# A change to a kernel

A Trainium2 kernel in raw Bass. Each change is traced through the code before it is run; then its result is given, and at the end why.

## The inputs

From the reference program:

~~~python
D_MODEL = 1024
BATCH = 1
SEQ = 128
DEPTH = 2
DEC_BATCH = 1
DEC_SEQ = 512
PAST_LEN = 128
GRID_W = 64
HY_W = 256
HY_ORDER = 2
N_BANDS = 8
POS_EMB = 1 + 2 * N_BANDS
FILT_HID = 64
N_HEADS = 8
Q_LORA = 256
KV_LORA = 128
NOPE_DIM = 64
ROPE_DIM = 32
V_DIM = 64
ROPE_BASE = 10000.0
Q_BLOCK = 128
FN_GROUPS = 4
FN_GROUP_W = 64
FN_W = FN_GROUPS * FN_GROUP_W
N_BRANCH = 3
D_FF = 2816
EPS = 1e-6
IN_COLS = 3 * HY_W + Q_LORA + KV_LORA + ROPE_DIM + FN_W + N_BRANCH * D_MODEL
kernel_name = 'hybrid_hyena_mla_fnet_diffusion_step'
_drawn_inputs = setup_inputs
def setup_inputs(seed: int = 0) -> dict:
    key = jax.random.key(seed)
    ks = jax.random.split(key, 32)
    f32 = jnp.float32
    def nrm(k, shape, scale=1.0):
        return jax.random.normal(k, shape, f32) * scale
    D = D_MODEL
    return {
        'x_prompt': nrm(ks[0], (BATCH, SEQ, D)),
        'x_sample': nrm(ks[1], (DEC_BATCH, DEC_SEQ, D)),
        'cache_ckv': nrm(ks[2], (DEC_BATCH, DEPTH, PAST_LEN, KV_LORA)),
        'cache_krope': nrm(ks[3], (DEC_BATCH, DEPTH, PAST_LEN, ROPE_DIM)),
        'c': nrm(ks[4], (DEC_BATCH, D)),
        'c_ctx': nrm(ks[5], (D,)),
        'w_ada': nrm(ks[6], (DEPTH, D, 9 * D), 0.5 * D ** -0.5),
        'b_ada': nrm(ks[7], (DEPTH, 9 * D), 0.01),
        'norm_g': 1.0 + nrm(ks[8], (DEPTH, 3, D), 0.05),
        'w_ffn_up': nrm(ks[9], (DEPTH, 2, D, 2 * D_FF), D ** -0.5),
        'w_ffn_down': nrm(ks[10], (DEPTH, 2, D_FF, D), D_FF ** -0.5),
        'w_in': nrm(ks[11], (DEPTH, D, IN_COLS), D ** -0.5),
        'hy_conv_w': nrm(ks[12], (DEPTH, 3, 3 * HY_W), 3 ** -0.5),
        'hy_conv_b': nrm(ks[13], (DEPTH, 3 * HY_W), 0.01),
        'hy_filt_w1': nrm(ks[14], (DEPTH, POS_EMB, FILT_HID), POS_EMB ** -0.5),
        'hy_filt_b1': nrm(ks[15], (DEPTH, FILT_HID), 0.1),
        'hy_filt_w2': nrm(ks[16], (DEPTH, FILT_HID, FILT_HID), FILT_HID ** -0.5),
        'hy_filt_b2': nrm(ks[17], (DEPTH, FILT_HID), 0.1),
        'hy_filt_w3': nrm(ks[18], (DEPTH, FILT_HID, 2 * HY_ORDER * HY_W), FILT_HID ** -0.5),
        'hy_skip': nrm(ks[19], (DEPTH, HY_ORDER, HY_W), 0.5),
        'w_hy_out': nrm(ks[20], (DEPTH, HY_W, D), HY_W ** -0.5),
        'q_norm_g': 1.0 + nrm(ks[21], (DEPTH, Q_LORA), 0.05),
        'w_qb': nrm(ks[22], (DEPTH, Q_LORA, N_HEADS * (NOPE_DIM + ROPE_DIM)), Q_LORA ** -0.5),
        'kv_norm_g': 1.0 + nrm(ks[23], (DEPTH, KV_LORA), 0.05),
        'w_kvb': nrm(ks[24], (DEPTH, KV_LORA, N_HEADS * (NOPE_DIM + V_DIM)), KV_LORA ** -0.5),
        'w_mla_o': nrm(ks[25], (DEPTH, N_HEADS * V_DIM, D), (N_HEADS * V_DIM) ** -0.5),
        'w_fnet': nrm(ks[26], (DEPTH, FN_W, D), FN_W ** -0.5),
        'w_out': nrm(ks[27], (DEPTH, D, D), D ** -0.5),
        'final_g': 1.0 + nrm(ks[28], (D,), 0.05),
    }
def setup_inputs(seed=0):
    import zlib
    import numpy as np
    out = dict(_drawn_inputs(seed))
    spreads = {}
    factors = {'cache_ckv': 8.0,
     'cache_krope': 8.0,
     'b_ada': 3.813,
     'hy_conv_b': 23.735,
     'hy_filt_b1': 6.957,
     'hy_filt_b2': 5.897,
     'q_norm_g': 8.0}
    for name, (base, spread) in spreads.items():
        noise = np.random.default_rng([zlib.crc32(name.encode()), seed]).standard_normal(out[name].shape)
        drawn = base * np.exp(spread * noise) if base else spread * noise
        out[name] = __import__('jax').numpy.asarray(drawn.astype(out[name].dtype))
    for name, factor in factors.items():
        out[name] = (out[name] * factor).astype(out[name].dtype)
    return out
~~~

## The kernel

This version passes the check below. Parts that the changes do not touch are left out, as marked.

~~~python
import math
from contextlib import ExitStack
from itertools import accumulate
import numpy as np
import concourse.bass as bass
import concourse.mybir as mybir
F32 = mybir.dt.float32
F32R = mybir.dt.float32r
ALU = mybir.AluOpType
ACT = mybir.ActivationFunctionType
AX = mybir.AxisListType
P = 128
D = 1024
KT = D // P
TL, TC = 512, 128
T = TL + TC
TH = T // 2
DEPTH = 2
PAST = 128
HYW = 256
NB = 8
FHID = 64
HEADS = 8
NOPE, ROPE, VD = 64, 32, 64
QK = NOPE + ROPE
KEYS = T + PAST
# ... lines 27 to 111 left out
        out.append([last.get(pos) for pos in at])
# ... lines 113 to 134 left out
FAST_GROUPS = [(0, 1), (2,), (5, 6), (3, 4)]
GROUP_OF = {b: n for n, bs in enumerate(FAST_GROUPS) for b in bs}
def arrivals():
    count, fast_count, out, fast_out = [0] * SLOTS, [[0] * SLOTS for _ in range(2)], [], {}
    for p, kind in enumerate(KINDS):
        if kind == "fast":
            g = FAST_OF[p]
            for half, bs in enumerate(FAST_HALVES):
                fast_count[half][g % SLOTS] += 16 * len(raw_spans(p, bs))
# ... lines 144 to 146 left out
        out.append(count[p % SLOTS])
    return out, fast_out
ARRIVED, FAST_ARRIVED = arrivals()
def products(n):
    order = []
    for q in range(n):
        if q == 0:
            order += [(0, "P1"), (0, "P2"), (0, "P5"), (0, "P6"), (1, "P1"), (0, "P7")]
        else:
            order += [(q, "P1")] * (q > 1) + [(q, "P2"), (q - 1, "P3"), (q, "P5"), (q, "P6"), (q - 1, "P4"), (q, "P7")]
    return order + [(n - 1, "P3"), (n - 1, "P4")]
PANEL_OF = {g: p for p, g in FAST_OF.items()}
# ... lines 159 to 161 left out
    _, at, q = PRODUCT_AT[g]
# ... lines 163 to 181 left out
def head_order():
    order = []
    for n in range(5 * HEADS + 2):
        if n < 5 * HEADS:
            if n % 10 == 0:
                for hd in (n // 5, n // 5 + 1):
                    order += [("Q", hd), ("F", 0)] + [("K", hd)] * (hd % 2 == 0) + [("QS", hd)] + [("F", 0)] * (hd == 0)
            order += [("S", n), ("F", 0)]
        if 1 <= n <= 5 * HEADS:
            order.append(("N", n - 1))
        if n >= 2:
# ... lines 193 to 200 stand in the diff
            panel = GATE_POS[fills // 8]
            first.setdefault(panel, at)
            done[panel] = at
            fills += 1
        elif what == "Q" and n % 2 == 0:
            first[HEAD_POS[n // 2]] = at
        elif what == "V":
            done[HEAD_POS[n]] = at
        elif what == "P":
            busy.append((order.index(("T", 5 * n + 3)), at))
    halves_at, ends = {}, {}
    for panel in range(HEADS_AT + 2, len(RING) + 2):
        at = done.get(panel - 3, -2) + ROUND_LAG
        for step in ("R", "R2", "L", "L2"):
# ... lines 215 to 220 left out
            assert at < first.get(panel, len(order) + 9)
            halves_at.setdefault(min(at, len(order) - 1), []).append((step, panel))
            at += HALF_LAG
    fills = HYENA_FILLS
    for at, (what, n) in enumerate(order):
        out.append((what, fills if what == "F" else n))
# ... lines 227 to 235 left out
def first_order():
    orders = [(l, o) for l in range(DEPTH) for o in range(2)]
# ... lines 238 to 242 left out
    ahead = [[("chain",)] + ada + at(0, "max") + ada, ada + at(1, "max") + [("add", 1)] + ada * 2, ada + at(2, "max") + [("add", 3)] + ada * 2]
    behind = [[("add", 0), ("small",), ("signs",)], [("add", 2)], ada]
# ... lines 245 to 257 left out
class Due:
    def __init__(self, start=()):
        self.n = dict(start)
    def __call__(self, sem, k=1):
        self.n[sem.name] = self.n.get(sem.name, 0) + k
        return self.n[sem.name]
    def now(self, sem):
        return self(sem, 0)
def program(nc, x, w_ada, w_up, w_down, w_mix, w_qkv, w_gate, w_proj, w_out, tables, small, cst_in, cvec, feats, par,
            w_first, fpar_in, c_cols, y_out, ckv_out, krope_out):
    ctx = ExitStack()
    with ctx:
        def sem(name):
            return ctx.enter_context(nc.semaphore(name))
        base = (nc.sbuf_base + 63) // 64 * 64
        def place(at, *specs):
            out = []
            for name, shape, dt in specs:
                out.append(nc.alloc_sbuf_tensor_at(name, shape, dt, offset=at))
                at += 4 * int(np.prod(shape[1:]))
                at = (at + 31) // 32 * 32
            return out, at
        (h, raw, whi), at = place(base, ("h", [P, KT, T], F32), ("raw", [P, SLOTS, PANEL], F32), ("whi", [P, SLOTS, PANEL], F32R))
        (wlo,), _ = place(base + 4 * KT * T, ("wlo", [P, SLOTS, PANEL], F32R))
        SM0 = at
# ... lines 283 to 291 left out
        (xh, xl), at = place(X0, ("x_hi", [P, 8, T], F32R), ("x_lo", [P, 8, T], F32R))
# ... lines 293 to 299 left out
        (ab2,), _ = place(ADAW, ("start_abs_taps2", [P, 5, HYW], F32))
        (w3b, fpar), _ = place(ADAW, ("start_w3", [P, 4 * HYW], F32), ("filter_params", [P, NFP], F32))
        (early, pieces), _ = place(N0, ("w_ada_early", [P, 4, D], F32), ("w_ada_rows", [P, KT, 4 * P], F32))
        (ab1, hid21), _ = place(N0 + 4 * 8 * D, ("start_abs_taps1", [P, 5, HYW], F32), ("start_filter_hidden1", [P, T], F32))
        (tb0, sd0, smraw), _ = place(
            X0, ("start_tables", [P, 2, 4, 2 * P], F32), ("start_taps", [P, 2, 5, 2 * HYW], F32), ("small_raw", [P, NSM], F32))
        (fqp,), _ = place(X0 + 4 * (16 * P + 20 * HYW + NSM), ("freq_pairs", [P, 2, 2, 2 * HYW], F32))
        (mz0, mz20, mk0, mr0), _ = place(
            W0, ("start_sin_h", [P, T], F32), ("start_sin_z", [P, T], F32), ("start_sin_k", [P, T], F32), ("start_sin_r", [P, T], F32))
        (asd0,), _ = place(N0 + 4 * 4 * D + 4 * 4 * P, ("start_taps_abs", [P, 5, 2 * HYW], F32))
        ada_rows = pieces[0:2, 0, :]
        (sq1, fqo), _ = place(W0, ("squares1", [P, T], F32), ("freq_out", [P, 2, 2 * HYW], F32))
        (hid20, ab0), _ = place(base + 4 * KT * T + 4 * (2 * SLOTS - 1) * PANEL,
                                ("start_filter_hidden", [P, T], F32), ("start_abs_taps0", [P, 5, HYW], F32))
        (ft0,), _ = place(base + 4 * KT * T + 4 * (2 * SLOTS - 1) * PANEL + 4 * T, ("start_features", [P, T], F32))
        (qa, kvr, krr), A0 = place(W0, ("q_low", [P, 2, T], F32), ("kv_low", [P, T], F32), ("k_rope_h2", [P, T], F32))
        (qnh, qnl), _ = place(W0, ("qn_hi", [P, 2, T], F32R), ("qn_lo", [P, 2, T], F32R))
# ... lines 317 to 321 left out
        XT = 4 * T
        XL = X0 + 8 * XT
        (fnh,), _ = place(X0, ("fnet_in_hi", [P, 2, T], F32R))
        (fah,), _ = place(X0 + 2 * XT, ("fnet_mid_hi", [P, 5, 512], F32R))
        (fal,), _ = place(XL + 2 * XT, ("fnet_mid_lo", [P, 5, 512], F32R))
        (fnl,), _ = place(XL, ("fnet_in_lo", [P, 2, T], F32R))
        (fq,), _ = place(base + 4 * 10 * HYW, ("filter_freq", [P, 5, 2 * HYW], F32))
        (uh, ul, art), _ = place(base, ("u_hi", [P, 5, HYW], F32R), ("u_lo", [P, 5, HYW], F32R), ("att_scaled", [P, 3, T], F32))
        (more,), _ = place(W0 + 4 * 4 * T, ("raw_more", [P, (RAW_RING - 4 * SLOTS) * BLK], F32))
        (wlo_more,), _ = place(W0 + 4 * 4 * T, ("wlo_more", [P, (RAW_RING - 4 * SLOTS) * BLK], F32R))
        nraw, _ = place(N0 + 4 * KT * T, ("n_sum_raw", [P, KT, T], F32))
        nraw, SUM = nraw[0], 4 * 4 * TH
        sum_at = [(X0 + 6 * XT, XL + 6 * XT), (SM0, SM0 + SUM), (SM0 + 2 * SUM, PR0)]
        sum_hi = [place(a, (f"n_sum_hi{i}", [P, 4, TH], F32R))[0][0][:, :, :] for i, (a, _) in enumerate(sum_at)] + [nh[:, 0:4, TH:T]]
        sum_lo = [place(b, (f"n_sum_lo{i}", [P, 4, TH], F32R))[0][0][:, :, :] for i, (_, b) in enumerate(sum_at)] + [nl[:, 0:4, TH:T]]
        sum_raw = [place(b, (f"n_sum_raw{i}", [P, 4, TH], F32))[0][0][:, :, :] for i, (_, b) in enumerate(sum_at)] + [nraw[:, 0:4, TH:T]]
        sum_tmp, _ = place(SM0, ("n_sum_tmp", [P, 4, TH], F32))
        (yh,), _ = place(X0 + 2 * XT, ("spec_hi", [P, 10, HYW], F32R))
        (yl,), _ = place(XL + 2 * XT, ("spec_lo", [P, 10, HYW], F32R))
        (asq_q,), _ = place(X0 + 6 * XT, ("att_sq_q", [P, 2, T], F32))
# ... lines 342 to 348 stand in the diff
        (qh,), _ = place(X0 + 6 * XT, ("q_hi", [P, 2, T], F32R))
        (ql,), _ = place(XL + 6 * XT, ("q_lo", [P, 2, T], F32R))
        gate_out, _ = place(CS0, ("gate_out0", [P, T], F32), ("gate_out1", [P, T], F32))
        (pch, pcl), _ = place(PR0 + 4000, ("ctx_probs_hi", [P, TC], F32R), ("ctx_probs_lo", [P, TC], F32R))
        khs, kls = (kh, kh1), (kl, kl1)
        assert max(end1, end3, end4) <= nc.sbuf_usable_end
        (gb, yc, prod), _ = place(W0, ("gates", [P, 3, 3, T], F32), ("mixed", [P, 2, T], F32), ("branch", [P, T], F32))
        tps = ctx.enter_context(nc.psum_tensor("tile_psum", [P, 2, 2, 512], F32))
        mps = ctx.enter_context(nc.psum_tensor("misc_psum", [P, 2, 2, 512], F32))
        def flat(ps, s):
            return ps[:, s].rearrange("p a b -> p (a b)")
        def halves(ap):
            return ap.rearrange("p (a b) -> p a b", a=2)
        def cst(name):
            return cs_t[:, CST[name][0]:CST[name][1]]
        def prm(name, a=0, b=None):
            lo, hi = PAR[name]
            return pr[:, lo + a:(hi if b is None else lo + b)]
# ... lines 367 to 374 left out
        raw_flat, hi_flat, lo_flat = [x_[:, :, :].rearrange("p s c -> p (s c)") for x_ in (raw, whi, wlo)]
# ... lines 376 to 380 left out
            return ring(lo_flat, wlo_more, r, n)
        def hi_at(h, n=1):
            return hi_flat[:, h * BLK:(h + n) * BLK]
        def probs(n):
            return prm("w3", 0, T) if n % 3 == 2 else pm[:, n % 3, :]
        def scores(s, qt):
# ... lines 387 to 398 stand in the diff
        tile_done = [sem(f"tile_done{s}") for s in range(2)]
        tile_free = [sem(f"tile_free{s}") for s in range(2)]
        misc_done = [sem(f"misc_done{s}") for s in range(2)]
        misc_free = [sem(f"misc_free{s}") for s in range(2)]
        dve_own = sem("dve_own")
        consts_in, small_in, par_in, fpar_arrived = sem("constants_in"), sem("small_in"), [sem(f"params_in{l}") for l in range(DEPTH)], sem("filter_params_in")
# ... lines 405 to 425 left out
        u_split, op_hi, z_new, z_split, y_done = sem("u_split"), sem("operand_hi"), sem("z_new"), sem("z_split"), sem("y_done")
# ... lines 427 to 485 left out
        def _(pe):
# ... lines 487 to 511 left out
            def mm3(outs, w, xs, first, last):
                for n, (a, b) in enumerate(((0, 0), (0, 1), (1, 0))):
                    for o, x_ in zip(outs, xs):
                        ins = pe.matmul(o, w[a], x_[b], start=first and n == 0, stop=last and n == 2)
                return ins
# ... lines 517 to 525 left out
            def all_read(frees):
                for f in frees:
                    pe.wait_ge(f, due.now(f) + 1)
            def xs_of(hi, lo, k):
                return [(hi[:, k, j * TH:(j + 1) * TH], lo[:, k, j * TH:(j + 1) * TH]) for j in range(2)]
            def gemm(p, b0, hi, lo, k0, n, each=None, low=False):
# ... lines 532 to 543 left out
                ins.then_inc(t.done, 1)
# ... lines 545 to 553 left out
            def coming(sem, n):
                now = due.now(sem)
                due(sem, n)
                return lambda k: (sem, now + (k + 1))
            held, norms_open = {}, {}
            def pair(i, j, n, hi, lo, each=None, mid=None):
# ... lines 560 to 577 left out
                ins.then_inc(t.done, 1)
# ... lines 579 to 586 left out
            def spread(j):
# ... lines 588 to 592 left out
                ins.then_inc(m.done, 1)
            def from_norm():
                now = due.now(n_ready)
# ... lines 596 to 609 left out
            def ffn(opened=False):
                coming_n = from_norm()
                for c, n in enumerate(CHUNKS):
                    steps = walk(n, first=c == 0)
                    now = due.now(hid_ready)
# ... lines 615 to 678 left out
            def fast_ffn(last_chunk=3):
                coming_n = from_norm()
                for c, n in enumerate(FAST_CHUNKS):
                    now = due.now(hid_ready)
# ... lines 683 to 702 left out
                    def rest():
# ... lines 704 to 712 left out
                        ins.then_inc(t.done, 1)
# ... lines 714 to 735 left out
            def mlp(n, l=0):
# ... lines 737 to 740 left out
                else:
                    if l == 0:
                        pe.wait_ge(sin_out, 1)
                    rows = slice(l * FHID, (l + 1) * FHID)
# ... lines 745 to 754 left out
            def l1_norms(l, o):
# ... lines 756 to 764 left out
                ins.then_inc(m.done, 1)
            def first_filter(l, o, f):
# ... lines 767 to 783 left out
                ins.then_inc(m.done, 1)
            mlp(0)
            rows = taken(slots.tile())
# ... lines 787 to 795 left out
            row_products(1).then_inc(rows.done, 1)
            def turn_rows():
                pe.wait_ge(rows.free, rows.free_at)
# ... lines 799 to 816 left out
            for l in range(DEPTH):
# ... lines 818 to 856 left out
                def to_channels_lo(p, part, ts, w_of):
                    panel_lo(p)
                    for c in range(2):
# ... lines 860 to 863 left out
                        if part == 1:
                            ins.then_inc(t.done, 1)
# ... lines 866 to 869 left out
                def channels(t):
# ... lines 871 to 875 left out
                    ins.then_inc(m.done, 1)
# ... lines 877 to 893 left out
                def to_freq(o, f, m, ps, hi, lo, cols):
# ... lines 895 to 908 left out
                    ins.then_inc(m.done, 1)
# ... lines 910 to 927 left out
                def low_sums():
# ... lines 929 to 935 left out
                    ins.then_inc(m.done, 1)
# ... lines 937 to 969 left out
                keys, vals, turned = [None] * HEADS, None, None
                for what, n in HEAD_ORDER:
                    h_, qt = n // 5, n % 5
                    if what == "Q":
# ... lines 974 to 978 left out
                        for k in range(2):
                            ins = mm3([mps[:, t.s, j, 0:TH] for j in range(2)], blk(s, 2 * (n % 2) + k),
                                      xs_of(qnh, qnl, k), k == 0, k == 1)
                        ins.then_inc(t.done, 1)
                    elif what == "K":
                        keys[n] = keys[n + 1] = m = taken(slots.misc())
                        ks = [slice(0, KEYS // 2), slice(KEYS // 2, KEYS)]
                        mm3([mps[:, m.s, j, 0:KEYS // 2] for j in range(2)], blk(s, 4),
                            [(ckh[:, j], ckl[:, j]) for j in ks], True, True).then_inc(m.done, 1)
                    elif what == "V":
                        s = panel0 + HEAD_POS[n]
                        vals = m = taken(slots.misc())
                        for kt in range(6):
                            kk = slice(kt * P, (kt + 1) * P)
                            ins = mm3([mps[:, m.s, kt // 3, (kt % 3) * P:(kt % 3 + 1) * P]], (ckh[:, kk], ckl[:, kk]),
                                      [blk(s, 5)], True, True)
                        ins.then_inc(m.done, 1)
                        freed[s] = (m.done, m.done_at)
                    elif what == "S":
                        if qt == 0:
                            if h_ % 2:
                                pe.wait_ge(keys_turned, l + 1)
                            pe.wait_ge(keys[h_].free, keys[h_].free_at)
                            pe.wait_ge(q_split, due(q_split))
                        m = misc()
                        kh_, kl_ = [x_[ROWS[h_ % 2], :] for x_ in (khs[h_ % 2], kls[h_ % 2])]
                        w = [x_[ROWS[h_ % 2], h_ % 2, qt * P:(qt + 1) * P] for x_ in (qh, ql)]
                        if qt < 4:
                            own = [slice(TC + j * TH, TC + (j + 1) * TH) for j in range(2)]
                            ins = mm3([mps[:, m, j, 0:TH] for j in range(2)], w, [(kh_[:, kk], kl_[:, kk]) for kk in own], True, True)
                        else:
                            ins = mm3([mps[:, m, 0, 0:P]], w, [(kh_[:, 0:TC], kl_[:, 0:TC])], True, True)
                        ins.then_inc(misc_done[m], 1)
                    elif what == "T":
                        turned = t = taken(slots.head_tile())
                        pe.wait_ge(prob_ready, due(prob_ready))
                        for kt in range(5 if qt < 4 else 1):
                            ins = pe.transpose(flat(tps, t.s)[:, kt * P:(kt + 1) * P], probs(n)[:, kt * P:(kt + 1) * P], ident)
                        ins.then_inc(t.done, 1)
                    elif what == "P":
# ... lines 1019 to 1032 stand in the diff
                        p = panel_hi()
                    for _, k0, n in PROJECTIONS:
                        if m == 0 and k0 == 6:
                            pe.wait_ge(x_back, due(x_back, 32))
                        gemm(p, m % 2 * KT + {2: 0, 6: 4, 0: 6}[k0], xh, xl, k0, n, None, m % 2 == 0 and k0 == 2)
                n_coming = coming(n_ready, KT)
# ... lines 1039 to 1046 left out
        def _(sp):
            due = Due()
            at, tiles_in = [0], [0]
            def ada_load(n):
                for _ in range(n):
# ... lines 1052 to 1059 left out
                    elif t < ADA_EARLY:
# ... lines 1061 to 1066 left out
            def load(src):
# ... lines 1068 to 1072 left out
                if KINDS[p] == "fast":
                    g = FAST_OF[p]
                    for half, bs in enumerate(FAST_HALVES):
                        for each in releases([RAW_BEFORE[p][b] for b in bs]):
# ... lines 1077 to 1079 left out
                        for b, r, n in raw_spans(p, bs):
                            c0 = (2 * half + b - bs[0]) * BLK
# ... lines 1082 to 1142 left out
        def _(pool):
# ... lines 1144 to 1154 left out
            for p, kind in enumerate(KINDS):
# ... lines 1156 to 1161 left out
                if p in PROJ_AT:
# ... lines 1163 to 1166 left out
                    for c in range(3 * KT):
                        if c == 3 * KT - 4:
                            pool.wait_ge(q_split, 1 + HEADS * (l + 1))
                            gates_kept(0)
                            pool.dma_start(gb[:, 0], g_keep[0]).then_inc(g_in[0], 16)
                        if c == 3 * KT - 1:
                            pool.wait_ge(prob_in, 5 * HEADS * (l + 1))
                            for hl, x_ in enumerate((xh, xl)):
                                pool.dma_start(x_[:, 6:8, :].bitcast(F32), x_keep[hl]).then_inc(x_back, 16)
# ... lines 1176 to 1193 left out
        def _(act):
# ... lines 1195 to 1226 left out
            def seen(slot):
                act.wait_ge(slot.done, slot.done_at)
# ... lines 1229 to 1235 left out
            def square(m, t=None):
                if t is not None:
                    act.wait_ge(t.free, t.free_at)
                act.activation(sq[:, :], h[:, m, :], ACT.Square).then_inc(sq_out, 1)
            def root(out, width, m, ready):
                act.activation(halves(out), mps[:, m.s, :, 0:TH], ACT.Sqrt, bias=eps, scale=1.0 / width).then_inc(ready, 1)
# ... lines 1242 to 1257 left out
            def squares_of(i, j):
                t = slots.tile()
                act.wait_ge(t.free, t.free_at)
                act.wait_ge(sq_used, due.now(sq_used))
# ... lines 1262 to 1289 left out
            def ffn(norm, last):
                for c, n in enumerate(CHUNKS):
                    for i, j in walk(n, first=c == 0):
# ... lines 1293 to 1295 left out
                        act.wait_ge(t.free, t.free_at)
                        act.activation(xh[:, i, tok], hf[:, i % 2, tok], ACT.Copy).then_inc(hid_hi, 1)
# ... lines 1298 to 1308 left out
            def split_hi(out, src, ready=op_hi):
                act.activation(out, src, ACT.Copy).then_inc(ready, 1)
            fast = [0]
            def fast_group(g, n):
                p, bs = PANEL_OF[g], FAST_GROUPS[n]
# ... lines 1314 to 1325 left out
            def keep_u2(g):
                act.wait_ge(product, product_at(g, "P6"))
                act.activation(hf[:, g % 2, 0:TH], mps[:, 0, g % 2, 0:TH], ACT.Copy).then_inc(u2_kept, 1)
            def keep_p1(g):
# ... lines 1330 to 1332 left out
                act.activation(sg[:, g % 2, 0:TH], mps[:, 0, g % 2, 0:TH], ACT.Copy).then_inc(p1_kept, 1)
            def keep_p5(g):
                act.wait_ge(product, product_at(g, "P5"))
                act.activation(hf[:, g % 2, TH:T], mps[:, 1, g % 2, 0:TH], ACT.Copy).then_inc(p5_kept, 1)
# ... lines 1337 to 1339 left out
            def fast_up(n):
                g0 = fast[0]
                fast[0] += n
                def hidden_hi(q, tok=slice(0, T)):
                    act.wait_ge(both_hidden, due(both_hidden))
                    act.activation(xh[:, q, tok], hf[:, (g0 + q) % 2, tok], ACT.Copy).then_inc(hid_hi, 1)
# ... lines 1346 to 1369 left out
            def sum_to_hi(i):
                act.wait_ge(n_sums, due(n_sums))
                act.activation(sum_hi[i], sum_raw[i], ACT.Copy).then_inc(n_sum_hi, 1)
            def fast_ffn(norm, last, before_last):
                for c, n in enumerate(FAST_CHUNKS):
                    if c == 0:
                        for i, j in walk(n, first=True):
# ... lines 1377 to 1379 left out
                            act.wait_ge(t.free, t.free_at)
                            act.activation(xh[:, i, tok], hf[:, i % 2, tok], ACT.Copy).then_inc(hid_hi, 1)
# ... lines 1382 to 1413 left out
            def first_filter(l, o, f):
                m = tile()
                if f < 4:
                    if l or o:
                        act.wait_ge(fq_kept[f], 32 * (2 * l + o))
                    act.activation(fqp[:, f, :, :], tps[:, m.s, :, :], ACT.Copy).then_inc(m.free, 1)
                    act.wait_ge(m.free, m.free_at)
# ... lines 1421 to 1425 left out
                act.activation(fqo[:, o, :], tps[:, m.s, 0, :], ACT.Copy).then_inc(m.free, 1)
                act.wait_ge(m.free, m.free_at)
# ... lines 1428 to 1463 left out
            act.activation(ada_rows[:, :], tps[0:2, t.s, 0, :], ACT.Copy).then_inc(t.free, 1)
# ... lines 1465 to 1476 left out
            for l in range(DEPTH):
# ... lines 1478 to 1511 left out
                act.wait_ge(n_ready, due.now(n_ready))
# ... lines 1513 to 1533 left out
                act.activation(halves(kvr[:, :]), tile2(t), ACT.Copy).then_inc(t.free, 1)
                act.wait_ge(t.free, t.free_at)
                low_squares()
                t = tile()
                act.activation(halves(krr[FHID:P, :]), tps[FHID:P, t.s, :, 0:TH], ACT.Copy).then_inc(t.free, 1)
                round_panel()
                act.wait_ge(t.free, t.free_at)
                act.dma_start(krope_out[l], krr[FHID:FHID + ROPE, TL:T]).then_inc(krope_stored, 16)
# ... lines 1542 to 1554 left out
                def forward(o, f):
# ... lines 1556 to 1558 left out
                    if (o, f) == (1, 2):
                        act.wait_ge(fn_lo[0].free, fn_lo[0].free_at)
                        for hl, x_ in enumerate((xh, xl)):
                            act.dma_start(x_keep[hl], x_[:, 6:8, :].bitcast(F32)).then_inc(x_kept, 16)
# ... lines 1563 to 1590 left out
                def inverse(o):
# ... lines 1592 to 1597 left out
                    split_hi(ckh[:, TC:T], art[:, 2, 0:TL], low_hi)
                    split_hi(ckh[:, T:KEYS], prm("ckv"), low_hi)
                    act.dma_start(ckv_out[l], art[:, 2, TL:T]).then_inc(stored, 16)
# ... lines 1601 to 1604 left out
                def gate_job(q):
# ... lines 1606 to 1608 left out
                    act.activation(gate_out[q // 2 % 2][:, q % 2 * TH:(q % 2 + 1) * TH], tps[:, 1, q % 2, 0:TH], ACT.Copy).then_inc(fill_free, 1)
# ... lines 1610 to 1618 left out
                def keep_z():
                    for c in range(2):
                        act.wait_ge(z_new, due(z_new))
                        split_hi(xh[:, c, :], hyx[:, 4 + c, :])
                act.wait_ge(stored, due(stored, 16))
                act.wait_ge(x_kept, due(x_kept, 32))
                for what, n in HEAD_ORDER:
                    h_, qt = n // 5, n % 5
                    if what == "Q":
# ... lines 1628 to 1630 left out
                        act.activation(halves(qf[N, :]), mps[N, t.s, :, 0:TH], ACT.Copy)
                        act.activation(qf[Q, TL:T], mps[Q, t.s, 1, TL - TH:TH], ACT.Copy).then_inc(q_copy, 1)
                    elif what == "K":
# ... lines 1634 to 1636 left out
                        for k_, N in zip(khs, NOPE_AT):
                            split_hi(halves(k_[N, :]), mps[N, m.s, :, 0:KEYS // 2])
                    elif what in ("R", "R2"):
                        round_half(what == "R2")
                    elif what == "QS":
                        act.wait_ge(q_roped, due(q_roped))
                        split_hi(qh[ROWS[n % 2], n % 2, :], qf[ROWS[n % 2], :])
                        if n == 1:
                            act.wait_ge(keys_cleared, l + 1)
                            act.activation(kh1[ROPE_AT[1], :], kh[ROPE_AT[0], :].bitcast(F32), ACT.Copy)
# ... lines 1647 to 1653 stand in the diff
                        act.wait_ge(prob_in, due(prob_in))
                        act.activation(keys_of(probs(n), qt), scores(m.s, qt), ACT.Exp, bias=stat[:, 3 + c:4 + c],
                                       scale=QK ** -0.5, accum_out=stat[:, 6 + c:7 + c]).then_inc(m.free, 1)
                    elif what == "T":
                        t = seen(slots.head_tile())
                        if qt < 4:
                            split_hi(pth[:, :, qt * P:(qt + 1) * P], flat(tps, t.s)[:, 0:T].rearrange("p (a t) -> p a t", a=5))
                        else:
                            split_hi(pch[:, :], tps[:, t.s, 0, 0:TC])
# ... lines 1663 to 1669 stand in the diff
                def gate(m):
                    act.wait_ge(g_in[m % 3], due(g_in[m % 3], 16))
                    act.activation(gb[:, m % 3], gb[:, m % 3], ACT.Sigmoid).then_inc(gate_on, 1)
                gate(0)
                for m in range(KT):
# ... lines 1675 to 1681 left out
                    split_hi(nh[:, m, :], yc[:, m % 2, :], hi_out)
# ... lines 1683 to 1687 left out
        def _(dve):
# ... lines 1689 to 1701 left out
            def split_half(b):
                p = at[0]
                at[0] += b
                if p < len(KINDS):
                    r, half = p % SLOTS, WIDTH.get(KINDS[p], PANEL) // 2
                    cols = slice(b * half, (b + 1) * half)
# ... lines 1708 to 1721 left out
            def seen(slot):
                dve.wait_ge(slot.done, slot.done_at)
# ... lines 1724 to 1730 left out
            def lo_part(out, src, hi, ready, after=None):
                after = op_hi if after is None else after
                dve.wait_ge(after, due(after))
                dve.tensor_tensor(out, src, hi.bitcast(F32), ALU.subtract).then_inc(ready, 1)
            def add_square():
                dve.wait_ge(sq_out, due(sq_out))
                dve.tensor_tensor(acc[:, :], acc[:, :], sq[:, :], ALU.add).then_inc(sq_used, 1)
# ... lines 1738 to 1745 left out
            def normalise(layer, i, j, m, ks):
# ... lines 1747 to 1760 left out
                for k in ks:
# ... lines 1762 to 1765 left out
                    if k + 1 == KT:
                        dve.sem_inc(m.free, 1)
# ... lines 1768 to 1810 left out
            def ada_step(n):
                for _ in range(n):
                    ada_tiles(1)
                    if tiles_done[0] == ADA_DOTS:
                        tiles_done[0] = ADA_EARLY
                        dve.sem_inc(ada_used, ADA_EARLY - ADA_DOTS)
# ... lines 1817 to 1819 left out
            def sum_squares(i, j):
# ... lines 1821 to 1829 left out
                if i == 3:
                    dve.sem_inc(sum_ready, 1)
            def update(section, i, j):
# ... lines 1833 to 1840 left out
                dve.wait_ge(t.free, t.free_at)
# ... lines 1842 to 1880 left out
            def ffn(f, norm, m1, last):
                plan = ADA_PLAN[0, 0]
                for c, n in enumerate(CHUNKS):
                    for i, j in walk(n, first=c == 0):
# ... lines 1885 to 1888 left out
                        dve.wait_ge(t.free, t.free_at)
# ... lines 1890 to 1926 left out
            def fast_sum11(g):
# ... lines 1928 to 1930 left out
                dve.tensor_tensor(y, y, tps[:, slots.tiles % 2, g % 2, 0:TH], ALU.add).then_inc(sum11, 1)
            def fast_sum22(g):
# ... lines 1933 to 1935 left out
                dve.tensor_tensor(y, y, mps[:, 0, g % 2, 0:TH], ALU.add).then_inc(sum22, 1)
            def fast_sum12(g):
# ... lines 1938 to 1940 left out
                dve.tensor_tensor(y, y, mps[:, 1, g % 2, 0:TH], ALU.add).then_inc(sum12, 1)
# ... lines 1942 to 2003 left out
            def fast_ffn(l, f, norm, m1, last):
                add, sub = ALU.add, ALU.subtract
# ... lines 2006 to 2009 left out
                for c, n in enumerate(FAST_CHUNKS):
                    if c:
                        fast_up(n, plan)
                    else:
                        for i, j in walk(n, first=True):
# ... lines 2015 to 2018 left out
                            dve.wait_ge(t.free, t.free_at)
# ... lines 2020 to 2067 left out
            def chain_in(bias):
                m = misc()
                dve.tensor_scalar(halves(mz20[:, :]), mps[:, m.s, :, 0:TH], bias, None, ALU.add).then_inc(m.free, 1)
                dve.wait_ge(m.free, m.free_at)
# ... lines 2072 to 2097 left out
            def first_taps(l, o, t, n):
# ... lines 2099 to 2107 left out
                dve.sem_inc(m.free, 1)
# ... lines 2109 to 2115 left out
            def norms(l, o):
                m = tile()
                iv = inv[:, 8 * l + 4 * o:8 * l + 4 * o + 4]
                dve.tensor_scalar(iv, tps[:, m.s, 0, 0:8:2], EPS, None, ALU.add).then_inc(m.free, 1)
                dve.wait_ge(m.free, m.free_at)
                dve.reciprocal(iv, iv).then_inc(l1_ready, 1)
                dve.wait_ge(l1_ready, due(l1_ready))
            for f in tile_free + misc_free + [q_split]:
                dve.sem_inc(f, 1)
# ... lines 2125 to 2141 left out
            def first_turned():
                m = misc()
                dve.tensor_copy(ada[:, ADA_DOTS:ADA_EARLY, :].rearrange("p t g -> p (t g)"), mps[:, m.s, 0, 0:8]).then_inc(m.free, 1)
                dve.wait_ge(m.free, m.free_at)
            dve.wait_ge(consts_in, due(consts_in, 16))
            def first_add(pair):
                for m in range(2):
                    dve.wait_ge(sq_out, due(sq_out))
                    dve.tensor_tensor(acc[:, :], acc[:, :], squares[m][:, :], ALU.add).then_inc(sq_used, 1)
                    dve.wait_ge(sq_used, due(sq_used))
                if pair == 3:
                    dve.sem_inc(sum_ready, 1)
                    dve.sem_inc(sum_ready, 1)
# ... lines 2155 to 2171 left out
            for l in range(DEPTH):
# ... lines 2173 to 2178 left out
                def fnet_lo(j):
                    t = tile()
                    tok = slice(j * TH, (j + 1) * TH)
                    dve.wait_ge(op_hi, due(op_hi, 2))
# ... lines 2183 to 2198 left out
                for c in range(6):
                    if c == 0:
                        dve.wait_ge(conv_in, due(conv_in, 4))
                        dve.wait_ge(t10.free, t10.free_at)
                        dve.wait_ge(t11.free, t11.free_at)
                    elif c > 1:
                        t = slots.tile()
                        dve.wait_ge(conv_in, due(conv_in, 2))
                        dve.wait_ge(t.free, t.free_at)
# ... lines 2208 to 2231 left out
                dve.sem_inc(v_ready, 1)
                dve.sem_inc(v_ready, 1)
# ... lines 2234 to 2256 left out
                def forward(o, f):
# ... lines 2258 to 2266 left out
                    dve.wait_ge(m.free, m.free_at)
                    dve.tensor_tensor(yf[:, f % 2, 0:HYW], p1[:, 0, :], p2[:, 1, :], ALU.subtract)
                    dve.tensor_tensor(yf[:, f % 2, HYW:], p2[:, 0, :], p1[:, 1, :], ALU.add).then_inc(freq_ready, 1)
# ... lines 2270 to 2284 left out
                def inverse(o):
# ... lines 2286 to 2290 left out
                    if o == 1:
                        dve.wait_ge(low_hi, due(low_hi, 4))
                        dve.tensor_tensor(ckl[:, 0:TC], art[:, 2, TL:T], ckh[:, 0:TC].bitcast(F32), ALU.subtract)
                        dve.tensor_tensor(ckl[:, TC:T], art[:, 2, 0:TL], ckh[:, TC:T].bitcast(F32), ALU.subtract).then_inc(low_split, 1)
                        dve.tensor_tensor(ckl[:, T:KEYS], prm("ckv"), ckh[:, T:KEYS].bitcast(F32), ALU.subtract).then_inc(low_split, 1)
# ... lines 2296 to 2306 left out
                    for c, t in enumerate(tiles):
                        v = hyx[:, 4 + c, :]
                        dve.wait_ge(t.free, t.free_at)
# ... lines 2310 to 2312 left out
                def low_sums():
                    m = slots.tile()
                    dve.wait_ge(m.free, m.free_at)
                    dve.reciprocal(lrr[:, 0:10], lrs[:, 0:10]).then_inc(low_inv, 1)
                    due(low_inv)
                def low_spread():
                    for rows, k0, g in (((kvr[:, :],), 2, "kv_g"), ((qa[:, 0, :], qa[:, 1, :]), 0, "q_g")):
                        m = misc()
                        for i, src in enumerate(rows):
                            dve.scalar_tensor_tensor(out=art[:, k0 + i, :], in0=src, scalar=prm(g, i, i + 1),
                                                     in1=flat(mps, m.s)[:, 0:T], op0=ALU.mult, op1=ALU.mult).then_inc(low_ready, 1)
                            dve.wait_ge(low_ready, due(low_ready))
                        dve.sem_inc(m.free, 1)
                        if k0 == 2:
                            dve.tensor_copy(kro[R, 0:TC], krr[R, TL:T])
                            dve.tensor_tensor(krt0[R, :], krr[R2, 0:TL], rope[R2, :], ALU.mult)
                            own(dve.tensor_tensor(kro[R, TC:T], krr[R, 0:TL], rope[R, :], ALU.mult))
                            dve.tensor_tensor(kro[R, TC:T], kro[R, TC:T], krt0[R, :], ALU.add).then_inc(krope_ready, 1)
# ... lines 2331 to 2337 left out
                dve.wait_ge(z_new, due.now(z_new) + 2)
                rotary_keys(kh, kl)
                split_at(HEADS_AT + 1)
                def keep_z():
                    for c in range(2):
                        lo_part(xl[:, c, :], hyx[:, 4 + c, :], xh[:, c, :], z_split)
# ... lines 2344 to 2350 left out
                for what, n in HEAD_ORDER:
                    h_, qt, c = n // 5, n % 5, n % 3
                    if what == "Q":
# ... lines 2354 to 2356 left out
                        for bank, c0, c1, t0, t1, g in SEGMENTS[:2]:
                            dve.tensor_tensor(krt[Q, t0:t1], mps[Q2, t.s, bank, c0:c1], rope[Q2, t0:t1], ALU.mult)
# ... lines 2359 to 2361 left out
                        dve.wait_ge(t.free, t.free_at)
                        dve.tensor_tensor(qf[Q, 0:TL], qf[Q, 0:TL], krt[Q, :], ALU.add).then_inc(q_roped, 1)
                        dve.wait_ge(q_roped, due(q_roped))
                    elif what == "K":
                        if n == 0:
                            keep_z()
                        m = misc()
                        for k_h, k_l, N, split in zip(khs, kls, NOPE_AT, (key_split, m.free)):
                            lo_part(halves(k_l[N, :]), mps[N, m.s, :, 0:KEYS // 2], halves(k_h[N, :]), split)
                    elif what in ("L", "L2"):
                        split_half(what == "L2")
                    elif what == "QS":
# ... lines 2374 to 2380 stand in the diff
                        dve.tensor_scalar(stat[:, 3 + c:4 + c], stat[:, c:c + 1], -QK ** -0.5, None, ALU.mult)\
                            .then_inc(prob_in, 1)
                    elif what == "N":
                        m = scored[n]
                        w = TL + PAST if qt < 4 else TC
                        dve.wait_ge(m.free, m.free_at)
# ... lines 2387 to 2389 left out
                    elif what == "T":
                        t = seen(slots.head_tile())
                        if qt < 4:
                            out, hi = [x_[:, :, qt * P:(qt + 1) * P] for x_ in (ptl, pth)]
                            lo_part(out, flat(tps, t.s)[:, 0:T].rearrange("p (a t) -> p a t", a=5), hi, t.free)
                        else:
                            lo_part(pcl[:, :], tps[:, t.s, 0, 0:TC], pch[:, :], t.free)
# ... lines 2397 to 2403 stand in the diff
                    y = yc[:, m % 2, :]
                    for at_b, (b, _, _) in enumerate(PROJECTIONS):
                        t = tile()
                        out = prod[:, :] if at_b else y
                        ins = dve.tensor_tensor(halves(out), halves(gb[:, m % 3, b, :]), tile2(t), ALU.mult)
                        ins.then_inc(t.free, 1)
                        dve.wait_ge(t.free, t.free_at)
                        if at_b == 1:
                            own(dve.tensor_tensor(y, y, prod[:, :], ALU.add))
                    dve.sem_inc(y_used, 1)
                    dve.tensor_tensor(y, y, prod[:, :], ALU.add).then_inc(y_done, 1)
                    if m % 2 == 0:
                        split_panel()
                    lo_part(nl[:, m, :], y, nh[:, m, :], n_ready, hi_out)
# ... lines 2418 to 2422 left out
def transform_tables():
# ... lines 2424 to 2431 left out
    c, s = odd(TL, np.concatenate([np.arange(TL // 2), np.arange(TL // 2) - TL]))
    of = np.concatenate([np.arange(TL)[own] for own in OF_TILE[:4]])
    fc, fs = whole(TL, (TL * 64) ** -0.5)
    tables = np.stack([panel(m) for m in (c[of], s[of], c.T / TL, s.T / TL, fc, -fs)])
    cc, cs = odd(TC, np.arange(TC))
# ... lines 2437 to 2439 left out
    gc, gs = whole(TC, (TC * 64) ** -0.5)
    small = np.concatenate([cc, cs, cc.T / TC, cs.T / TC] + bd + [gc, -gs], axis=1)
# ... lines 2442 to 2477 left out
    return np.concatenate(bs, axis=1)
def feature_major(a):
    return np.ascontiguousarray(a.T.reshape(-1, P, a.shape[0]).transpose(1, 0, 2))
def lay_out(inp):
# ... lines 2482 to 2496 left out
    for l in range(DEPTH):
# ... lines 2498 to 2504 left out
        for i in range(4):
            hs = (2 * i, 2 * i + 1)
            qs = [[qb[k, :, hh, :NOPE], qb[k, :, hh, NOPE:], qb[k, :, hh, NOPE:][:, swap]] for hh in hs for k in range(2)]
            bs = [np.concatenate(parts if at < 2 else parts[1:] + parts[:1], axis=1) for at, parts in enumerate(qs)]
# ... lines 2509 to 2535 left out
    for l in range(DEPTH):
        rows = slice(l * FHID, (l + 1) * FHID)
        fpar[:17, FP_W1 + l * FHID:FP_W1 + (l + 1) * FHID] = inp["hy_filt_w1"][l]
        fpar[rows, FP_W2:FP_W2 + P] = np.tile(inp["hy_filt_w2"][l], (1, 2))
# ... lines 2540 to 2570 left out
~~~

## The check

Each version is built for the chip and then run in the instruction-level simulator with its race detector on. The run must end, and the outputs must be finite and agree with the reference within bounds. A version can fail by a data race, a semaphore race, a deadlock, NaN or inf, wrong values, a read of memory that it has not written, or a refusal by the build. The simulator fills memory that was never written with NaN and refuses most reads of bytes that still belong to an earlier tile.

## Change 1, to the kernel above

~~~diff
--- before.py
+++ after.py
@@ -193,8 +193,11 @@
             order += [("T", n - 2)] + [("F", 0)] * (n != 2)
             if n % 5 == 1:
                 order += [("P", (n - 2) // 5)]
+            elif n % 5 == 2 and n > 5:
+                order.append(("X", n // 5 - 1))
         if n % 10 == 1 and n < 5 * HEADS:
             order.append(("V", n // 10))
+    order.append(("X", HEADS - 1))
     done, first, fills, out, busy = {}, {}, HYENA_FILLS, [], []
     for at, (what, n) in enumerate(order):
         if what == "F":
@@ -342,7 +345,9 @@
         (asq_kv,), _ = place(XL + 6 * XT, ("att_sq_kv", [P, T], F32))
         (krt0,), _ = place(XL, ("k_rope_tmp", [P, TL], F32))
         (pth, ptl), _ = place(base, ("probs_t_hi", [P, 5, TL], F32R), ("probs_t_lo", [P, 5, TL], F32R))
-        (vh, vl, krt), _ = place(SM0, ("v_hi", [P, KEYS], F32R), ("v_lo", [P, KEYS], F32R), ("q_rope_tmp", [P, TL], F32))
+        (vals2, krt), _ = place(SM0, ("v_parts", [P, KEYS // P, 4, VD], F32R), ("q_rope_tmp", [P, TL], F32))
+        v_at = [[vals2[:, :, b, :].rearrange("p (a k) v -> p a k v", a=2) for b in bs] for bs in ((0, 3), (1, 2))]
+        (xraw,), _ = place(XL, ("x_raw", [P, 8, T], F32))
         (kh, kl, kh1, kl1, pm, qf, ckh, ckl), end4 = place(
             A0, ("k_hi", [P, KEYS], F32R), ("k_lo", [P, KEYS], F32R), ("k_hi1", [P, KEYS], F32R), ("k_lo1", [P, KEYS], F32R),
             ("probs", [P, 2, T], F32), ("q_f32", [P, T], F32), ("ckv_hi", [P, KEYS], F32R), ("ckv_lo", [P, KEYS], F32R))
@@ -387,12 +392,15 @@
             return mps[:, s, :, 0:TH] if qt < 4 else mps[:, s, 0, 0:TC]
         def keys_of(p, qt):
             return halves(p) if qt < 4 else p[:, 0:TC]
+        def v_psum(m, e):
+            return mps[:, m.s, :, 0:KEYS // 2].rearrange("p a (k e v) -> p a k e v", k=3, e=2)[:, :, :, e, :]
         def smat(ap, at, n=P):
             return ap[:, at:at + n]
         loaded, low_loaded = [sem(f"panel_loaded{s}") for s in range(SLOTS)], [sem(f"panel_low_loaded{s}") for s in range(SLOTS)]
         hi_ready, lo_ready = sem("panel_hi_ready"), sem("panel_lo_ready")
         early_in, piece_in = [sem(f"ada_early_in{k}") for k in range(4)], [sem(f"ada_rows_in{k}") for k in range(2)]
         cols_in, cols_on, turned_out, w3_in = sem("c_cols_in"), sem("c_cols_silu"), sem("ada_turned"), [sem(f"w3_in{l}") for l in range(DEPTH)]
+        x_half, x_sum, x_split, low_values = sem("x_half_out"), sem("x_summed"), sem("x_split"), sem("low_values_part")
         ada_late = [sem(f"ada_late_in{k}") for k in range(2)]
         ada_in, ada_used = [sem(f"ada_in{k}") for k in range(2)], sem("ada_used")
         ada_half = sem("ada_half_done")
@@ -1019,14 +1027,17 @@
                         for t in (turned, vals):
                             pe.wait_ge(t.free, t.free_at)
                         t = taken(slots.head_tile())
+                        both = [vals2[:, kt, n % 2 * 2:n % 2 * 2 + 2, :].rearrange("p b v -> p (b v)") for kt in range(6)]
                         for kt in range(5):
-                            kk = slice((kt + 1) * P, (kt + 2) * P)
-                            mm3([tps[:, t.s, 0, :]], (vh[:, kk], vl[:, kk]), [(pth[:, kt, :], ptl[:, kt, :])], kt == 0, kt == 4)
-                        mm3([tps[:, t.s, 1, 0:TC]], (vh[:, 0:TC], vl[:, 0:TC]), [(pch[:, :], pcl[:, :])], True, True)\
-                            .then_inc(t.done, 1)
+                            for x_ in (pth, ptl):
+                                pe.matmul(tps[:, t.s, 0, :], both[kt + 1], x_[:, kt, :], start=kt == 0 and x_ is pth, stop=kt == 4 and x_ is ptl)
+                        for x_ in (pch, pcl):
+                            ins = pe.matmul(tps[:, t.s, 1, 0:TC], both[0], x_[:, :], start=x_ is pch, stop=x_ is pcl)
+                        ins.then_inc(t.done, 1)
                     elif what == "F":
                         part_of_gate(n)
                 all_read(tile_free)
+                pe.wait_ge(x_split, HEADS * (l + 1))
                 pe.wait_ge(fill_free, 48 * (l + 1))
                 for m in range(KT):
                     if m % 2 == 0:
@@ -1647,7 +1658,8 @@
                             act.activation(kl1[ROPE_AT[1], :], kl[ROPE_AT[0], :].bitcast(F32), ACT.Copy).then_inc(keys_turned, 1)
                     elif what == "V":
                         m = misc()
-                        split_hi(halves(vh[:, :]), mps[:, m.s, :, 0:KEYS // 2])
+                        for e in range(2):
+                            split_hi(v_at[0][e], v_psum(m, e))
                     elif what == "S":
                         m = misc()
                         c = n % 3
@@ -1663,7 +1675,12 @@
                     elif what == "P":
                         t = seen(slots.head_tile())
                         rows = slice((n % 2) * VD, (n % 2 + 1) * VD)
-                        split_hi(xh[rows, 2 + n // 2, :], flat(tps, t.s)[rows, 0:T])
+                        other = slice((1 - n % 2) * VD, (2 - n % 2) * VD)
+                        act.activation(xraw[rows, 2 + n // 2, :], flat(tps, t.s)[other, 0:T], ACT.Copy).then_inc(x_half, 1)
+                    elif what == "X":
+                        rows = slice((n % 2) * VD, (n % 2 + 1) * VD)
+                        act.wait_ge(x_sum, due(x_sum))
+                        split_hi(xh[rows, 2 + n // 2, :], xraw[rows, 2 + n // 2, :])
                     elif what == "F":
                         after_fill(n)
                 gate_job(47)
@@ -2374,7 +2391,8 @@
                         lo_part(ql[ROWS[n % 2], n % 2, :], qf[ROWS[n % 2], :], qh[ROWS[n % 2], n % 2, :], q_split)
                     elif what == "V":
                         m = misc()
-                        lo_part(halves(vl[:, :]), mps[:, m.s, :, 0:KEYS // 2], halves(vh[:, :]), m.free)
+                        for e in range(2):
+                            lo_part(v_at[1][e], v_psum(m, e), v_at[0][e], (low_values, m.free)[e])
                     elif what == "S":
                         scored[n] = m = misc()
                         own(dve.tensor_reduce(stat[:, c:c + 1], scores(m.s, qt), AX.XY if qt < 4 else AX.X, ALU.max))
@@ -2397,7 +2415,14 @@
                     elif what == "P":
                         t = seen(slots.head_tile())
                         rows = slice((n % 2) * VD, (n % 2 + 1) * VD)
-                        lo_part(xl[rows, 2 + n // 2, :], flat(tps, t.s)[rows, 0:T], xh[rows, 2 + n // 2, :], t.free)
+                        dve.wait_ge(x_half, due(x_half))
+                        y = xraw[rows, 2 + n // 2, :]
+                        dve.tensor_tensor(y, y, flat(tps, t.s)[rows, 0:T], ALU.add).then_inc(t.free, 1)
+                        dve.wait_ge(t.free, t.free_at)
+                        dve.sem_inc(x_sum, 1)
+                    elif what == "X":
+                        rows = slice((n % 2) * VD, (n % 2 + 1) * VD)
+                        lo_part(xl[rows, 2 + n // 2, :], xraw[rows, 2 + n // 2, :], xh[rows, 2 + n // 2, :], x_split)
                 dve.sem_inc(heads_done, 1)
                 for m in range(KT):
                     dve.wait_ge(gate_on, due(gate_on))
~~~

### Trace

**Step 1. Hunks in order.**
- `head_order`: adds ("X", n//5-1) at n%5==2, n>5, and a final ("X", 7).
- Placement: `vals2` [P,6,4,64] F32R replaces `vh` and `vl` at SM0; `v_at` gives views of it; `xraw` F32 aliases XL.
- `v_psum`: a view of the misc PSUM tile by head parity e.
- New semaphores: x_half, x_sum, x_split, low_values.
- PE "P": the stationary operand becomes [hi|lo] or [lo|hi], with two matmuls per key tile. A wait on x_split follows the heads.
- ACT: "V" does two splits, "P" copies one half across partitions, "X" splits.
- DVE: "V" does two low parts, "P" sums, "X" makes the low part.

**Step 2. Where X falls.** n=6 gives P0 and n=7 gives X0. n=12 gives X1. n=37 gives X6. n=41 gives ("P", 39//5=7), n=42 is outside the range, and the appended X7 closes the list. There are eight X per layer, each after its P. Fill entries are neither added nor removed, so the 48 counted by `fill_free` stand. Inserted entries shift the positions used for the half-panel schedule. Its assertion compares `at` with `first`, and some of its lines are left out, so the margin cannot be worked out. PE, ACT and DVE loop over the same `HEAD_ORDER`, so their relative order stays common.

**Step 3. Space.** `vh` and `vl` took 2·768·4 = 6144 bytes. `vals2` takes 6·4·64·4 = 6144 bytes. `krt` keeps its offset. `xraw` adds nothing: XL is X0+8·XT, where `xl` already lies. Do X rows meet `ql` at XL+6·XT? The index 2+n//2 runs 2 to 5, so it stays below 6, and it stays above `krt0` in row 0.

**Step 4. Which block holds what.** `bs` (0,3) makes hi for e=0 block 0 and hi for e=1 block 3. (1,2) makes lo for e=0 block 1 and lo for e=1 block 2. For head 0, `both` takes blocks 0:2, so output partitions 0..63 are the hi product and 64..127 the lo product. `rows` is 0:64 and `other` is 64:128. For head 1 it takes blocks 2:4, [lo1, hi1]. `rows` 64:128 is hi and `other` 0:64 is lo. Both parities match. Adding the halves gives (hi+lo)·(pth+ptl), which includes the lo·lo product that was missing before. The value is right.

**Step 5. The views.** `v_psum` splits 384 columns as k=3, e=2, v=64. The V matmul places key tile kt at bank kt//3, column (kt%3)·128, so a·3+k is kt. The `v_at` split "(a k)" agrees. Each operand has three free dims (a, k, v), which fits a three-pattern tensor_tensor with 3-D patterns. Only one VectorE input is in PSUM.

**Step 6. Accumulation flags.** In bank 0, start is set only for kt=0 with pth and stop for kt=4 with ptl, giving ten matmuls. In bank 1, pch starts and pcl stops. Each group has its own bank. `ins` is the final matmul, and matmuls complete in program order, so `t.done` covers all twelve. Output is 512 columns, one bank.

**Step 7. V on two engines.** ACT issues `split_hi(v_at[0][0], ...)` and then e=1, each raising op_hi. DVE waits one op_hi and reads the same misc tile for e=0. Can ACT's e=1 read overlap DVE's e=0 read? Nothing printed orders them. They share banks and all partitions. The Trainium skill's PSUM page says even read against read by two engines on one bank and quadrant collides on silicon. The K step differs if its two `NOPE_AT` slices lie on different partitions, which the zip over head parity suggests. This is a real hazard on the chip. In terms of bytes, both are reads of PSUM, while the SBUF destinations are disjoint blocks (3 and 1), so no data conflict exists. Whether the check reports a read pair is not shown.

**Step 8. V counts and reuse.** There are two op_hi increments against two waits. The e=1 low part raises m.free, and DVE is a FIFO with the e=0 part before it, so PE's wait on `vals.free` covers all blocks. low_values is never waited on, which is harmless. Next overwrite: at n=11, P1 is issued before V1. ACT and DVE touch `vals2` only after V1's matmul is done, and the PE order puts P1's reads before that.

**Step 9. P handover.** ACT waits t.done, copies `other` into `xraw[rows]` and raises x_half. Input and output start on 64-partition boundaries, and the passing code already shifts partitions in an activation (`kh1[ROPE_AT[1]]`). DVE waits x_half (1 for head 0, 8 for head 7, 16 at the end of layer 1), so the ACT read of PSUM and write of `xraw` are finished. It adds in place and raises t.free. The tile is thus released after both readers, and here no bank overlap arises. DVE waits its own t.free before `sem_inc(x_sum)`, so the sum has landed when ACT sees it.

**Step 10. First write of xraw.** The XL+2·XT region held `yl` and the fnet lows. ACT writes after P0's tile is done, and PE reached P0 only after the spectral matmuls that read them, in order. Their DVE writes precede those matmuls. That closes on the t.done wait.

**Step 11. X.** ACT waits x_sum and splits `xraw` into `xh`, raising op_hi. DVE waits op_hi and then writes `xl` over `xraw` at equal addresses. ACT's read is finished by then. The subtraction is elementwise at identical addresses, not shifted, so the two-port overlap warning does not bite. P no longer raises op_hi and X does. Both queues hold the same order, so the counts pair. No cycle: ACT P, DVE P, ACT X, DVE X go in one direction, and PE waits on none of it until the end.

**Step 12. End of heads.** x_split gains 8 per layer, and PE waits 8 and then 16. That covers `xl` and, through op_hi, `xh` before the projection gemm. All four new semaphores only grow and each has one producer. Whether a left-out line still names `vh` or `vl` cannot be seen.

**Step 13. Weighing.** Arithmetic, layout, counts and reuse all hold. The riskiest access by bytes is the in-place `xl` write over `xraw`, closed by `lo_part`'s wait on op_hi. The remaining doubt is the unordered pair of PSUM reads in V. It changes no byte in a model of data hazards, but would be reported if read collisions are checked. The forecast leans to a pass, with that bank conflict as the main alternative.

Verdict before the run: it passes the check (chance of passing: 58 in 100).

### Result

The version failed with a data race.

~~~text
PsumBankConflict: PSUM bank conflict (core 0): DVE READ(misc_psum) and the earlier Activation READ(misc_psum) both use PSUM bank 6, partitions 0-31, and nothing orders them: the earlier instruction is Activation instruction #359 and engine DVE is only synchronized with Activation instructions through #358.
Prior Instruction I-24592 : ACT Activation out=[dt.float32r@v_parts_135_set+192:[[1536, 128], [256, 6], [1, 64]]] in=[dt.float32@misc_psum_set+1088:[[2048, 128], [512, 2], [128, 3], [1, 64]], 0, 1, 0] func=ActivationFunctionType.Copy  update:S[operand_hi]++1
Current Instruction I-29295 : DVE TensorTensor wait:S[operand_hi]>=24 out=[dt.float32r@v_parts_135_set+64:[[1536, 128], [256, 6], [1, 64]]] in=[dt.float32@misc_psum_set+1024:[[2048, 128], [512, 2], [128, 3], [1, 64]], dt.float32@v_parts_135_set:[[1536, 128], [256, 6], [1, 64]]] op=AluOpType.subtract  update:S[low_values_part]++1
~~~

## Trying a fix

Step 7 found this fault: DVE #29295 reads `misc_psum` for e=0 after `operand_hi` reaches 24, while ACT #359, the e=1 split, still reads bank 6. DVE must wait for both increments before its first read; changing only DVE keeps both ACT signals and all counts.

~~~diff
--- before.py
+++ after.py
@@ -2393,5 +2393,8 @@
                         m = misc()
                         for e in range(2):
-                            lo_part(v_at[1][e], v_psum(m, e), v_at[0][e], (low_values, m.free)[e])
+                            if e == 0:
+                                dve.wait_ge(op_hi, due(op_hi, 2))
+                            dve.tensor_tensor(v_at[1][e], v_psum(m, e), v_at[0][e].bitcast(F32), ALU.subtract)\
+                                .then_inc((low_values, m.free)[e], 1)
                     elif what == "S":
                         scored[n] = m = misc()
~~~

The first DVE read of the V tile now follows both ACT reads, so bank 6 has one reader at a time. The `op_hi` total stays at two per V, and `m.free` still follows both low parts. ACT waits for nothing new, so no cycle arises. P already orders its PSUM reads through `x_half`. A hidden fault in the `xraw` reuse or in a left-out line is the remaining risk; a pass is likely. Chance of passing: 82 in 100.

The patched version passed the check.

The run confirms that a DVE wait for both `op_hi` increments closes the race, and no second fault appeared; the patched version was not run on a chip. The patch cures the fault. It gives up the overlap of DVE's e=0 low part with ACT's e=1 split and keeps the rest of the change. In "#29295" the number is the message's name I-29295, not a position in DVE's queue as #359 is in ACT's.

## Why change 1 failed

The rule comes from the message and from the Trainium skill's PSUM page: two engines on one bank and quadrant collide, ScalarE reads with VectorE reads included, raising an error and mostly returning wrong data. A chip would be at risk whenever the two reads overlap (not run). Before the change, ACT read the V tile once, and `lo_part` waited for that split's increment before DVE's one read.

The trace in hindsight. Step 7 asked the deciding question and answered "Nothing printed orders them." It then set it aside with "Whether the check reports a read pair is not shown", and step 13 weighed it as a mere alternative to a pass. But the check's own list of failures names data races, and the PSUM page counts reads against reads as collisions. Nothing had been found that orders the pair, so the forecast should have been a failure by a data race.

Step 7's contrast with "K" rests on `NOPE_AT`, whose values are not printed. Step 11's claim "PE waits on none of it until the end" is too wide: PE's next "P" waits for `turned.free`, which DVE raises in a "T" that stands behind earlier "P" and "X" entries in DVE's queue. That did not cause this failure. Step 9's claim that no bank overlap arises in "P" holds, since `dve.wait_ge(x_half, due(x_half))` stands before DVE's read.

To carry over. When one PSUM read per engine is split into several with a handshake after each, check that each read of one engine is ordered, in either direction, against every read of the other engine on that bank and quadrant. Making the second engine's first read wait for the first engine's last read is one way. Two unordered reads by different engines on one PSUM bank and quadrant count as a conflict even when their columns are disjoint.
